# A change to a kernel

A Trainium2 kernel in Tile for eight cores. Each change is traced through the code before it is run; then its result is given, and at the end why.

## The inputs

From the reference program:

~~~python
D_MODEL = 1024
BATCH = 1
SEQ = 256
DEPTH = 1
PLE_DIM = 256
ATTN_HEADS = 8
HEAD_DIM = 64
ATTN_WIDTH = ATTN_HEADS * HEAD_DIM
MOBA_BLOCK = 256
MOBA_TOPK = 3
Q_CHUNK = 128
REL_BUCKETS = 32
REL_MAX_DIST = 128
SSM_WIDTH = 512
SSM_GROUP = 16
SSM_GROUPS = SSM_WIDTH // SSM_GROUP
SSM_STATE = 64
DT_MIN = 1e-3
DT_MAX = 1e-1
IN_SIZES = (ATTN_WIDTH, ATTN_WIDTH, ATTN_WIDTH, ATTN_WIDTH,
            SSM_WIDTH, SSM_WIDTH,
            D_MODEL, D_MODEL)
IN_WIDTH = sum(IN_SIZES)
IN_SPLITS = tuple(int(s) for s in np.cumsum(IN_SIZES)[:-1])
DEEPNORM_ALPHA = (2.0 * DEPTH) ** 0.25
DEEPNORM_BETA = (8.0 * DEPTH) ** -0.25
LN_EPS = 1e-5
kernel_name = "moba_s5_gated_hybrid_deepnorm"
_drawn_inputs = setup_float32
def setup_float32(seed: int = 0) -> dict:
    key = jax.random.key(0)
    ks = jax.random.split(key, 20)
    f32 = jnp.float32
    def nrm(k, shape, scale):
        return scale * jax.random.normal(k, shape, f32)
    n = jnp.arange(SSM_STATE, dtype=f32)
    return {
        'x': nrm(ks[0], (BATCH, SEQ, D_MODEL), 1.0),
        'p': nrm(ks[1], (DEPTH, BATCH, SEQ, PLE_DIM), 1.0),
        'w_in': nrm(ks[2], (DEPTH, D_MODEL, IN_WIDTH), D_MODEL ** -0.5),
        'w_attn_proj': nrm(ks[3], (DEPTH, ATTN_WIDTH, D_MODEL), ATTN_WIDTH ** -0.5),
        'w_ssm_proj': nrm(ks[4], (DEPTH, SSM_WIDTH, D_MODEL), SSM_WIDTH ** -0.5),
        'w_out': nrm(ks[5], (DEPTH, D_MODEL, D_MODEL), DEEPNORM_BETA * D_MODEL ** -0.5),
        'ssm_a_re': -0.5 * jnp.exp(nrm(ks[6], (DEPTH, SSM_GROUPS, SSM_STATE), 0.05)),
        'ssm_a_im': math.pi * n + nrm(ks[7], (DEPTH, SSM_GROUPS, SSM_STATE), 0.01),
        'ssm_log_dt': jax.random.uniform(ks[8], (DEPTH, SSM_GROUPS), f32,
                                         math.log(DT_MIN), math.log(DT_MAX)),
        'ssm_b_re': nrm(ks[9], (DEPTH, SSM_GROUPS, SSM_STATE, SSM_GROUP), (2 * SSM_GROUP) ** -0.5),
        'ssm_b_im': nrm(ks[10], (DEPTH, SSM_GROUPS, SSM_STATE, SSM_GROUP), (2 * SSM_GROUP) ** -0.5),
        'ssm_c_re': nrm(ks[11], (DEPTH, SSM_GROUPS, SSM_GROUP, SSM_STATE), SSM_STATE ** -0.5),
        'ssm_c_im': nrm(ks[12], (DEPTH, SSM_GROUPS, SSM_GROUP, SSM_STATE), SSM_STATE ** -0.5),
        'ssm_d': nrm(ks[13], (DEPTH, SSM_WIDTH), 1.0),
        'w_glu': nrm(ks[14], (DEPTH, SSM_WIDTH, 2 * SSM_WIDTH), SSM_WIDTH ** -0.5),
        'w_ple_gate': nrm(ks[15], (DEPTH, D_MODEL, D_MODEL), D_MODEL ** -0.5),
        'w_ple_proj': nrm(ks[16], (DEPTH, PLE_DIM, D_MODEL), PLE_DIM ** -0.5),
        'ln_g': 1.0 + nrm(ks[17], (DEPTH, D_MODEL), 0.02),
        'ln_b': nrm(ks[18], (DEPTH, D_MODEL), 0.02),
        'rel_bias': nrm(ks[19], (REL_BUCKETS, ATTN_HEADS), 0.5),
    }
def setup_float32(seed=0):
    import zlib
    import numpy as np
    out = dict(_drawn_inputs(seed))
    spreads = {}
    factors = {'ssm_a_re': 64.0,
     'ssm_a_im': 64.0,
     'ssm_log_dt': 64.0,
     'ssm_b_re': 64.0,
     'ssm_b_im': 64.0,
     'ssm_c_re': 64.0,
     'ssm_c_im': 64.0,
     'ln_g': 8.237,
     'ln_b': 8.331,
     'rel_bias': 4.79}
    for name, (base, spread) in spreads.items():
        noise = np.random.default_rng([zlib.crc32(name.encode()), seed]).standard_normal(out[name].shape)
        drawn = base * np.exp(spread * noise) if base else spread * noise
        out[name] = __import__('jax').numpy.asarray(drawn.astype(out[name].dtype))
    for name, factor in factors.items():
        out[name] = (out[name] * factor).astype(out[name].dtype)
    return out
def setup_inputs():
    return {k: jnp.asarray(v).astype(jnp.bfloat16) for k, v in setup_float32(0).items()}
~~~

## The kernel

This version passes the check below. Lines that stand in the diff are not repeated here, as marked.

~~~python
import math
import numpy as np
import ml_dtypes
from concourse import mybir
import concourse.bass as bass
BF = mybir.dt.bfloat16
F32 = mybir.dt.float32
AF = mybir.ActivationFunctionType
OP = mybir.AluOpType
AX = mybir.AxisListType
PSUM = bass.MemoryType.PSUM
L = 8
NCH = 256 // L
NL = L + 1
NE = NL + 1
NI = NE + NCH
MAGIC = 12582912.0
NEG = -1.0e30
ALPHA = 2.0 ** 0.25
LN_EPS = 1e-5
GROUPS = [list(range(8))]
def input_shard_spec():
    r = ("core_a", "core_b", "hbm")
    return {
        "w_attn_proj": (None, None, r),
        "w_ssm_proj": (None, None, r),
        "w_out": (None, None, r),
        "w_ple_gate": (None, None, r),
        "w_ple_proj": (None, None, r),
        "ssm_a_re": (None, r, None),
        "ssm_a_im": (None, r, None),
        "ssm_log_dt": (None, r),
        "ssm_b_re": (None, r, None, None),
        "ssm_b_im": (None, r, None, None),
        "ssm_c_re": (None, r, None, None),
        "ssm_c_im": (None, r, None, None),
        "ssm_d": (None, r),
        "ln_g": (None, r),
        "ln_b": (None, r),
    }
def _bucket(d):
    if d < 16:
        return d
    return min(31, 16 + int(math.log(d / 16.0) / math.log(8.0) * 16))
def _onehot():
    oh = np.zeros((33, 384), np.float32)
    for i in range(383):
        dist = 255 - i
        oh[_bucket(dist) if dist >= 0 else 32, i] = 1.0
    return oh.astype(ml_dtypes.bfloat16)
def kernel(tc, ins, outs):
    nc = tc.nc
    out = outs[0]
    oh_d = nc.inline_tensor(_onehot(), name="oh_d")
    with tc.sbuf_pool(name="sb", bufs=1) as sb, tc.tile_pool(name="pw", bufs=1, space=PSUM) as pwp, tc.tile_pool(
        name="ps", bufs=7, space=PSUM
# ... lines 57 to 64 stand in the diff
        ar = T([128, 2], BF, "ar")
        ai = T([128, 2], BF, "ai")
        xs = T([128, 2, 1024], BF, "xs")
        xv = ins["x"].rearrange("o (a p) n -> p (o a) n", p=128)
        s0 = ins["ssm_log_dt"][:, :]
        dma(out=ld[:], in_=s0.to_broadcast([128, 4]))
        dma(out=ai[:], in_=ins["ssm_a_im"].rearrange("o (q h) p -> (o h p) q", h=2))
        dma(out=ar[:], in_=ins["ssm_a_re"].rearrange("o (q h) p -> (o h p) q", h=2))
        dma(out=xs[:, 0], in_=xv[:, 0])
        bri = T([128, 2, 2, 16], BF, "bri")
        pid = nc.sync.partition_id()
        wv = ins["w_in"].rearrange("o (p k) (s n) -> p (o k) s n", p=128, n=512)
        wgv = ins["w_in"].rearrange("o (p k) n -> p (o k) n", p=128)
        wu = T([128, 8, 64], BF, "wu")
        dma(out=wu[:], in_=wv[:, :, 4, bass.ds(64 * pid, 64)])
        dma(out=bri[:, 0], in_=ins["ssm_b_re"].rearrange("o (q h) p c -> (o h p) q c", h=2))
        dma(out=bri[:, 1], in_=ins["ssm_b_im"].rearrange("o (q h) p c -> (o h p) q c", h=2))
# ... lines 82 to 87 stand in the diff
        def heat(n, N=512):
            for _ in range(n):
                PE.matmul(pwarm[:, 0:N], warm[:, 0:128], warm[:, 0:N], start=True, stop=True)
        wsm = T([1, 2], F32, "wsm")
        def preload(f):
            S.activation(wsm[:, 0:1], warm[0:1, 0:1], f)
        preload(AF.Exp)
        pidv = nc.vector.partition_id()
        V.memset(xs[0:1, 1, 0:1], 0.0)
        S.dma_start(out=xs[:, 1], in_=xv[:, 1])
        off2 = T([128, 2, NI], F32, "off2")
        V.memset(off2[:, 0], 0.25)
        V.memset(off2[:, 1], 0.0)
        epst = T([128, 1], F32, "epst")
# ... lines 102 to 108 stand in the diff
        z2 = T([128, 4, 224], BF, "z2")
        V.memset(z2[:], 0.0)
        rho = T([128, 2, 2, NCH], F32, "rho")
        V.memset(rho[:], 0.0)
        idxs = T([128, 2, NI], F32, "idxs")
        G.iota(idxs[:, :, 0:NE], pattern=[[0, 2], [1, NE]], base=0, channel_multiplier=0, allow_small_or_imprecise_dtypes=True)
        G.iota(idxs[:, :, NE:], pattern=[[0, 2], [L, NCH]], base=L, channel_multiplier=0, allow_small_or_imprecise_dtypes=True)
        ident_t = T([128, 128], BF, "ident_t")
        G.memset(ident_t[:], 1.0)
        G.affine_select(out=ident_t[:], in_=ident_t[:], pattern=[[-1, 128]], compare_op=OP.is_equal, fill=0.0, base=0, channel_multiplier=1)
        ident = ident_t[:]
        G.memset(rb[32:33, :], NEG)
        nid = T([128, 128], BF, "nid")
        G.tensor_scalar(out=nid[:], in0=ident, scalar1=-1.0, scalar2=None, op0=OP.mult)
        anti_t = T([128, 128], BF, "anti_t")
        G.memset(anti_t[:], 1.0)
        G.affine_select(out=anti_t[:], in_=anti_t[:], pattern=[[1, 128]], compare_op=OP.is_equal, fill=0.0, base=-127, channel_multiplier=1)
        anti = anti_t[:]
        G.tensor_copy(
            out=z2[:, :, 96:128].rearrange("p g (e c) -> p g e c", e=2),
            in_=ident.rearrange("p (e g c) -> p g e c", e=2, g=4),
        )
        def win(t, sec):
            dma(out=t, in_=wv[:, :, sec, bass.ds(64 * pid, 64)])
        wqk = T([128, 8, 2, 64], BF, "wqk")
        wz = T([128, 8, 2, 64], BF, "wz")
        wvv = T([128, 8, 64], BF, "wvv")
        wg = T([128, 2, 8, 128], BF, "wg")
        wglu = T([128, 4, 2, 64], BF, "wglu")
        wat = T([128, 4, 128], BF, "wat")
        wss = T([128, 4, 128], BF, "wss")
        wpg = T([128, 8, 128], BF, "wpg")
        dsk = T([64, 1], BF, "dsk")
        win(wqk[:, :, 0], 0)
        win(wqk[:, :, 1], 1)
        win(wz[:, :, 1], 5)
        win(wz[:, :, 0], 3)
        for s in range(2):
            dma(
# ... lines 148 to 163 stand in the diff
        mx = T([128, 2, 128], BF, "mx")
        mxg = [T([128, 8, 128], BF, f"mxg{h}") for h in range(2)]
        st = [T([128, 6], F32, f"st{h}") for h in range(2)]
        stg = [T([128, 8, 6], F32, f"stg{h}") for h in range(2)]
        yo = [T([128, 128], BF, f"yo{h}") for h in range(2)]
        yog = [T([128, 8, 128], BF, f"yog{h}") for h in range(2)]
        with tc.collective(
            replica_groups=GROUPS,
            shared_outs=[t[:] for t in [*ogg, *gyg, *y2g, *mxg, *stg, *yog]],
            sems=12,
        ) as cc:
            nsem = [0]
            def exchange(dst, src, pat, **sizes):
                s = cc.sems[nsem[0]]
                nsem[0] += 1
                inc = cc.remote_dma_broadcast_einops(dst, src, remote_sem=s, repeat=pat, sizes=sizes or None)
# ... lines 180 to 186 stand in the diff
                S.activation(dt[64 * h : 64 * h + 64], ld[64 * h : 64 * h + 64, h::2], AF.Exp)
            lr = T([128, 2], F32, "lr")
            tt = T([128, 2], F32, "tt")
            mag = T([128, 2, NE], F32, "mag")
            tn = T([128, 2, 2, NI], F32, "tn")
            rn = T([128, 2, 2, NI], F32, "rn")
            fr_ = T([128, 2, 2, NI], F32, "fr_")
            trig = T([128, 2, 2, NI], F32, "trig")
            den = T([128, 2], F32, "den")
            den2 = T([128, 2], F32, "den2")
            den3 = T([128, 2], F32, "den3")
            rden = T([128, 2], F32, "rden")
            iv = T([128, 2, 2], F32, "iv")
            V.tensor_tensor(out=lr[:], in0=dt[:], in1=ar[:], op=OP.mult)
            V.scalar_tensor_tensor(out=tt[:], in0=dt[:], scalar=1.0 / (2 * math.pi), in1=ai[:], op0=OP.mult, op1=OP.mult)
            V.tensor_tensor(out=den[:], in0=ar[:], in1=ar[:], op=OP.mult)
            V.tensor_tensor(out=den2[:], in0=ai[:], in1=ai[:], op=OP.mult)
            for q in range(2):
                S.activation(mag[:, q], idxs[:, 0, 0:NE], AF.Exp, scale=lr[:, q : q + 1])
            preload(AF.Sin)
            V.scalar_tensor_tensor(out=tn[:, 0], in0=idxs[:], scalar=tt[:, 0:1], in1=off2[:], op0=OP.mult, op1=OP.add)
            V.scalar_tensor_tensor(out=tn[:, 1], in0=idxs[:], scalar=tt[:, 1:2], in1=off2[:], op0=OP.mult, op1=OP.add)
            V.tensor_tensor(out=den3[:], in0=den[:], in1=den2[:], op=OP.add)
            V.tensor_scalar(out=rn[:], in0=tn[:], scalar1=MAGIC, scalar2=MAGIC, op0=OP.add, op1=OP.subtract)
            V.reciprocal(out=rden[:], in_=den3[:])
            V.tensor_tensor(out=fr_[:], in0=tn[:], in1=rn[:], op=OP.subtract)
            V.tensor_tensor(out=iv[:, 0], in0=ar[:], in1=rden[:], op=OP.mult)
            V.tensor_tensor(out=iv[:, 1], in0=ai[:], in1=rden[:], op=OP.mult)
# ... lines 215 to 221 stand in the diff
            def xcopy(eng, a, b):
                o = xT[:, 4 * b : 4 * b + 4, 128 * a : 128 * a + 128]
                i_ = pts[a][b][:, 0:512].rearrange("p (k t) -> p k t", k=4)
                if eng is S:
                    S.copy(o, i_)
# ... lines 227 to 234 stand in the diff
            wp = T([128, 4, 2, L, 16], BF, "wp")
            for n, (b_, e_) in enumerate(((0, 0), (1, 1), (1, 0), (0, 1))):
                V.tensor_tensor(
                    out=wp[:, n],
                    in0=bri[:, b_].unsqueeze(2).to_broadcast([128, 2, L, 16]),
# ... lines 240 to 245 stand in the diff
            ep = T([128, 3, 2, NL], F32, "ep")
            G.tensor_tensor(out=dl[:], in0=E[:, :, :, 1:], in1=E[:, :, :, 0:NL], op=OP.subtract)
            G.tensor_tensor(out=g1[:], in0=dl[:], in1=iv[:, 0].unsqueeze(2).unsqueeze(3).to_broadcast([128, 2, 2, NL]), op=OP.mult)
            G.tensor_tensor(out=g2[:], in0=dl[:], in1=iv[:, 1].unsqueeze(2).unsqueeze(3).to_broadcast([128, 2, 2, NL]), op=OP.mult)
            G.tensor_tensor(out=ep[:, 0], in0=g1[:, :, 0], in1=g2[:, :, 1], op=OP.add)
            G.tensor_tensor(out=ep[:, 1], in0=g1[:, :, 1], in1=g2[:, :, 0], op=OP.subtract)
# ... lines 252 to 274 stand in the diff
                    PE.matmul(
                        pc[64 * e : 64 * e + 64, ri * 64 : ri * 64 + 64],
                        cri[:, ri],
                        ident[0:64, 0:64],
                        start=True,
                        stop=True,
# ... lines 281 to 294 stand in the diff
                    PE.matmul(
                        p8[:, g * NCH : g * NCH + NCH],
                        z2[:, g, 96 - 16 * l : 224 - 16 * l],
                        u2[:, 7 - l :: 8],
                        start=(l == 0),
                        stop=(l == L - 2),
                    )
            w1 = T([128, 2, 2, 128], BF, "w1")
            u8 = T([128, 4, NCH], BF, "u8")
            pcv = pc[:, 0:128].rearrange("p (r q h c) -> p r q h c", r=2, q=2, h=2)
# ... lines 305 to 319 stand in the diff
                    for h in range(2):
                        PE.matmul(
                            pS[64 * h : 64 * h + 64, (ri * 2 + q) * NCH : (ri * 2 + q + 1) * NCH],
                            w1[:, ri, q, 64 * h : 64 * h + 64],
                            u8[:, 2 * q + h],
                            start=True,
# ... lines 326 to 353 stand in the diff
            r2 = T([128, 2, 2, NCH], F32, "r2")
            sr = T([128, 2, 2, NCH], F32, "sr")
            gg = T([128, 2, 2, NCH], F32, "gg")
            V.tensor_tensor(out=r1[:], in0=pSv, in1=cosb, op=OP.mult)
            V.tensor_tensor(out=r2[:], in0=pSv[:, ::-1], in1=spm[:], op=OP.mult)
            V.tensor_tensor(out=sr[:], in0=r1[:], in1=r2[:], op=OP.add)
            V.tensor_tensor_scan(
                out=gg[:].rearrange("p r q k -> p (r q k)"),
                data0=rho[:].rearrange("p r q k -> p (r q k)"),
                data1=sr[:].rearrange("p r q k -> p (r q k)"),
                initial=0.0,
                op0=OP.mult,
                op1=OP.add,
            )
            h1 = T([128, 2, 2, NCH], F32, "h1")
            h2 = T([128, 2, 2, NCH], F32, "h2")
            hh = T([128, 2, 2, NCH], BF, "hh")
            V.tensor_tensor(out=h1[:], in0=gg[:], in1=cosb, op=OP.mult)
# ... lines 372 to 447 stand in the diff
            pr = [T([128, 128], BF, "pr0"), T([128, 256], BF, "pr1")]
            rs = [T([128, 1], F32, "rs0"), T([128, 1], F32, "rs1")]
            for h in range(2):
# ... lines 451 to 459 stand in the diff
            for h in range(2):
                for s in (1, 0):
                    for k in range(4):
                        PE.matmul(
                            pgl[h][64:128, s * 128 : s * 128 + 128], wglu[:, k, s], gyg[h][:, k], start=(k == 0), stop=(k == 3), tile_position=(0, 64)
                        )
            for h in range(2):
# ... lines 467 to 479 stand in the diff
            pin = T([128, 2, 256], BF, "pin")
            xo = T([128, 2, 128], BF, "xo")
            wo = T([128, 8, 128], BF, "wo")
            lg = T([128, 128], BF, "lg")
            lb = T([128, 128], BF, "lb")
            G.memset(wpg[0:1, 0, 0:1], 0.0)
            dma(out=wpg[:], in_=ins["w_ple_gate"].rearrange("o (p k) n -> p (o k) n", p=128))
            dma(out=pin[:], in_=ins["p"].rearrange("o b (a q) n -> q (o b a) n", q=128))
# ... lines 488 to 494 stand in the diff
            S.activation(tgh[:], pgs[:, 0:256], AF.Tanh, scale=0.5)
            tgs = T([128, 256], F32, "tgs")
            G.tensor_scalar(out=tgs[:], in0=tgh[:], scalar1=0.25, scalar2=0.25, op0=OP.mult, op1=OP.add)
            pga = P("pga")
            for k in range(8):
                PE.matmul(pga[:, 0:256], wg[:, 0, k], xT[:, k], start=(k == 0), stop=(k == 7))
            po = [P("po0"), P("po1")]
            for h in range(2):
                n = 128 * (h + 1)
                V.tensor_copy(out=prT[:, 128 * h : 128 * h + n], in_=ppt[h][:, 0:n])
                PE.matmul(po[h][0:64, 0:128], vs[:, 0], prT[:, 128 * h : 128 * h + 128], start=True, stop=(h == 0))
                if h == 1:
                    PE.matmul(po[h][0:64, 0:128], vs[:, 1], prT[:, 256:384], start=False, stop=True)
                V.tensor_tensor(out=og[:, h], in0=po[h][0:64, 0:128], in1=sz[0:64, 128 * h : 128 * h + 128], op=OP.mult)
# ... lines 509 to 564 stand in the diff
                V.scalar_tensor_tensor(out=nrm[:, h], in0=pre[:, h], scalar=mv[:, h, 0:1], in1=lg[:], op0=OP.subtract, op1=OP.mult)
                V.reciprocal(out=rstd[:, h : h + 1], in_=sd[:, h : h + 1])
                V.scalar_tensor_tensor(out=yo[h][:], in0=nrm[:, h], scalar=rstd[:, h : h + 1], in1=lb[:], op0=OP.mult, op1=OP.add)
                exchange(yog[h][:], yo[h][:], "R p n -> S p R n")
                dma(out=ov[:, h], in_=yog[h][:].rearrange("p r n -> p (r n)"))
~~~

## The check

Each version is built for the chip and then run in the instruction-level simulator with its race detector on. The run must end, and the outputs must be finite and agree with the reference within bounds. A version can fail by a data race, a semaphore race, a deadlock, NaN or inf, wrong values, a read of memory that it has not written, or a refusal by the build. The simulator fills memory that was never written with NaN and refuses most reads of bytes that still belong to an earlier tile. Tile gives a tile its slot at its first write; tiles of one tag take their slots in the order in which the code first writes them, while other ready work may be reordered; a deadlock over slots is found when the kernel is built.

## Change 1, to the kernel above

~~~diff
--- before.py
+++ after.py
@@ -53,12 +53,12 @@
     out = outs[0]
     oh_d = nc.inline_tensor(_onehot(), name="oh_d")
     with tc.sbuf_pool(name="sb", bufs=1) as sb, tc.tile_pool(name="pw", bufs=1, space=PSUM) as pwp, tc.tile_pool(
-        name="ps", bufs=7, space=PSUM
+        name="ps", bufs=12, space=PSUM
     ) as pp, tc.manual_schedule():
         def T(shape, dt, name):
             return sb.tile(shape, dt, name=name)
-        def P(name, dt=F32, n=512):
-            return pp.tile([128, n], dt, name=name, tag="ps")
+        def P(name, dt=F32):
+            return pp.tile([128, 256 if dt == F32 else 512], dt, name=name, tag="ps")
         V, S, G, PE = nc.vector, nc.scalar, nc.gpsimd, nc.tensor
         dma = nc.sync.dma_start
         ld = T([128, 4], BF, "ld")
@@ -82,9 +82,11 @@
         cri = T([64, 2, 64], BF, "cri")
         rb = T([33, 8], BF, "rb")
         onehot = T([33, 384], BF, "onehot")
+        dma(out=onehot[:], in_=oh_d[:, :])
         warm = T([128, 512], BF, "warm")
         V.memset(warm[:], 0.0)
         pwarm = pwp.tile([128, 512], F32, name="pwarm")
+        pb = pwp.tile([128, 512], F32, name="pb")
         def heat(n, N=512):
             for _ in range(n):
                 PE.matmul(pwarm[:, 0:N], warm[:, 0:128], warm[:, 0:N], start=True, stop=True)
@@ -102,7 +104,7 @@
         V.memset(epst[:], 4 * LN_EPS)
         ct = T([128, 2, 2, 32], F32, "ct")
         V.memset(ct[:], 0.0)
-        kt = T([64, L, 2, 32], BF, "kt")
+        kt = T([128, 4, 2, 2, 32], BF, "kt")
         V.memset(kt[:], 0.0)
         bmk = T([128, 2, 2, 32], BF, "bmk")
         V.memset(bmk[:], 0.0)
@@ -148,16 +150,15 @@
                 out=wglu[:, :, s],
                 in_=ins["w_glu"].rearrange("o (p k) (s n) -> p (o k) s n", p=128, s=2)[:, :, s, bass.ds(64 * pid, 64)],
             )
-        dma(out=rb[0:32, :], in_=ins["rel_bias"][:, :])
+        dma(out=dsk[:], in_=ins["ssm_d"].rearrange("o c -> c o"))
         win(wvv[:], 2)
-        dma(out=onehot[:], in_=oh_d[:, :])
+        tz = T([128, 256], BF, "tz")
+        db = T([1, 383], BF, "db")
         dma(out=wss[:], in_=ins["w_ssm_proj"].rearrange("o (p k) n -> p (o k) n", p=128))
-        dma(out=wg[:, 1], in_=wgv[:, :, bass.ds(4096 + 128 * pid, 128)])
-        dma(out=wat[:], in_=ins["w_attn_proj"].rearrange("o (p k) n -> p (o k) n", p=128))
         HS = ((0, 128), (128, 256))
         og = T([64, 2, 128], BF, "og")
         ogg = [T([128, 4, 128], BF, f"ogg{h}") for h in range(2)]
-        gy = T([64, 2, 128], BF, "gy")
+        gy = T([128, 128], BF, "gy")
         gyg = [T([128, 4, 128], BF, f"gyg{h}") for h in range(2)]
         y2 = T([128, 2, 128], BF, "y2")
         y2g = [T([128, 4, 128], BF, f"y2g{h}") for h in range(2)]
@@ -180,7 +181,7 @@
                 cc.wait_inc(s, inc, acquire=[dst])
             G.dma_start(out=cri[:, 0], in_=ins["ssm_c_re"].rearrange("o g c p -> (o g c) p"))
             G.dma_start(out=cri[:, 1], in_=ins["ssm_c_im"].rearrange("o g c p -> (o g c) p"))
-            G.dma_start(out=dsk[:], in_=ins["ssm_d"].rearrange("o c -> c o"))
+            G.dma_start(out=rb[0:32, :], in_=ins["rel_bias"][:, :])
             heat(7)
             dt = T([128, 2], F32, "dt")
             for h in range(2):
@@ -215,7 +216,7 @@
             S.activation(trig[:], fr_[:], AF.Sin, scale=6.283185)
             xT = T([128, 8, 256], BF, "xT")
             heat(4, 128)
-            pts = [[P(f"xt{a}{b}", BF, 1024) for b in range(2)] for a in range(2)]
+            pts = [[P(f"xt{a}{b}", BF) for b in range(2)] for a in range(2)]
             for a in range(2):
                 for kk in range(8):
                     PE.transpose(pts[a][kk // 4][:, (kk % 4) * 128 : (kk % 4) * 128 + 128], xs[:, a, kk::8], ident)
@@ -227,8 +228,11 @@
                 else:
                     eng.tensor_copy(out=o, in_=i_)
             xcopy(V, 0, 0)
-            xcopy(S, 0, 1)
+            xcopy(V, 0, 1)
             xcopy(S, 1, 0)
+            spm = T([128, 2, 2, NCH], F32, "spm")
+            S.copy(spm[:, 0], trig[:, :, 1, NE:])
+            S.activation(spm[:, 1], trig[:, :, 1, NE:], AF.Copy, scale=-1.0)
             E = T([128, 2, 2, NE], F32, "E")
             V.tensor_tensor(out=E[:], in0=trig[:, :, :, 0:NE], in1=mag[:].unsqueeze(2).to_broadcast([128, 2, 2, NE]), op=OP.mult)
             xcopy(V, 1, 1)
@@ -240,6 +244,7 @@
                     in1=E[:, :, e_, 0:L].unsqueeze(3).to_broadcast([128, 2, L, 16]),
                     op=OP.mult,
                 )
+            G.tensor_copy(out=rho[:, :, :, 1:], in_=mag[:, :, L : L + 1].unsqueeze(1).to_broadcast([128, 2, 2, NCH - 1]))
             dl = T([128, 2, 2, NL], F32, "dl")
             g1 = T([128, 2, 2, NL], F32, "g1")
             g2 = T([128, 2, 2, NL], F32, "g2")
@@ -252,23 +257,25 @@
             G.tensor_tensor(out=ep[:, 2], in0=g2[:, :, 0], in1=g1[:, :, 1], op=OP.subtract)
             for h in range(2):
                 G.tensor_copy(out=bmk[64 * h : 64 * h + 64, :, :, 16 * h : 16 * h + 16], in_=bri[64 * h : 64 * h + 64])
-            pu = P("pu")
             u2 = T([128, 256], BF, "u2")
-            V.memset(u2[64:128, 0:1], 0.0)
+            pu0 = P("pu0")
+            pu1 = [P("pu1a"), P("pu1b")]
             for a in range(2):
                 for k in range(8):
                     for e in range(2):
+                        t = pu0 if a == 0 else pu1[e]
                         PE.matmul(
-                            pu[64 * e : 64 * e + 64, a * 128 : a * 128 + 128],
+                            t[64 * e : 64 * e + 64, 0:128],
                             wu[:, k],
                             xT[:, k, a * 128 : a * 128 + 128],
                             start=(k == 0),
                             stop=(k == 7),
                             tile_position=(0, 64 * e),
                         )
-                S.copy(u2[0:64, a * 128 : a * 128 + 128], pu[0:64, a * 128 : a * 128 + 128])
-                n = 128 - a
-                S.copy(u2[64:128, a * 128 + 1 : a * 128 + 1 + n], pu[64:128, a * 128 : a * 128 + n])
+            S.copy(u2[0:64, 0:128], pu0[0:64, 0:128])
+            S.copy(u2[64:128, 1:129], pu0[64:128, 0:128])
+            V.tensor_copy(out=u2[0:64, 128:256], in_=pu1[0][0:64, 0:128])
+            S.copy(u2[64:128, 129:256], pu1[1][64:128, 0:127])
             pc = P("pc")
             for ri in range(2):
                 for e in range(2):
@@ -281,14 +288,11 @@
                         tile_position=(0, 64 * e),
                     )
             pw = [P("pw0"), P("pw1")]
-            def w1t(ri):
+            for ri in range(2):
                 for q in range(2):
                     o = pw[ri][:, q * 128 : q * 128 + 128]
                     PE.matmul(o, wp[:, 2 * ri, q].rearrange("p l c -> p (l c)"), ident, start=True, stop=False)
                     PE.matmul(o, wp[:, 2 * ri + 1, q].rearrange("p l c -> p (l c)"), nid[:] if ri == 0 else ident, start=False, stop=True)
-            w1t(0)
-            heat(4, 128)
-            w1t(1)
             p8 = P("p8")
             for g in range(4):
                 for l in range(0, L, 2):
@@ -305,15 +309,15 @@
             for h in range(2):
                 S.copy(ct[64 * h : 64 * h + 64, 0, :, 16 * h : 16 * h + 16], pcv[64 * h : 64 * h + 64, 0, :, h])
                 S.activation(ct[64 * h : 64 * h + 64, 1, :, 16 * h : 16 * h + 16], pcv[64 * h : 64 * h + 64, 1, :, h], AF.Copy, scale=-1.0)
-            V.tensor_copy(out=w1[:, 0].rearrange("p q s -> p (q s)"), in_=pw[0][:, 0:256])
-            S.copy(w1[:, 1].rearrange("p q s -> p (q s)"), pw[1][:, 0:256])
+            for ri in range(2):
+                S.copy(w1[:, ri].rearrange("p q s -> p (q s)"), pw[ri][:, 0:256])
             S.copy(u8[:].rearrange("p g k -> p (g k)"), p8[:, 0:128])
-            spm = T([128, 2, 2, NCH], F32, "spm")
-            S.copy(rho[:, :, :, 1:], mag[:, :, L : L + 1].unsqueeze(1).to_broadcast([128, 2, 2, NCH - 1]))
-            S.copy(spm[:, 0], trig[:, :, 1, NE:])
-            S.activation(spm[:, 1], trig[:, :, 1, NE:], AF.Copy, scale=-1.0)
             preload(AF.Gelu)
-            heat(6, 128)
+            pqk = P("pqk")
+            def qk(ks):
+                for k in ks:
+                    PE.matmul(pqk[:, 0:256], wqk[:, k].rearrange("p s n -> p (s n)"), xT[:, k], start=(k == 0), stop=(k == 7))
+            qk(range(4))
             pS = P("pS")
             for ri in range(2):
                 for q in range(2):
@@ -326,28 +330,34 @@
                             stop=True,
                             tile_position=(0, 64 * h),
                         )
-            pqk = P("pqk")
-            for k in range(8):
-                PE.matmul(pqk[:, 0:256], wqk[:, k].rearrange("p s n -> p (s n)"), xT[:, k], start=(k == 0), stop=(k == 7))
+            qk(range(4, 8))
             qT = T([64, 256], BF, "qT")
             kT = T([64, 256], BF, "kT")
             S.activation(qT[:], pqk[0:64, 0:256], AF.Copy, scale=0.125)
             S.copy(kT[:], pqk[64:128, 0:256])
             ca = T([128, 4, NL, 2, 32], BF, "ca")
-            def cprod(eng, n, l0, l1):
+            def cprod(eng, n):
                 c_, e_ = ((0, 0), (1, 1), (0, 2), (1, 0))[n]
                 eng.tensor_tensor(
-                    out=ca[:, n, l0:l1],
-                    in0=ct[:, c_].unsqueeze(1).to_broadcast([128, l1 - l0, 2, 32]),
-                    in1=ep[:, e_, :, l0:l1].rearrange("p q l -> p l q").unsqueeze(3).to_broadcast([128, l1 - l0, 2, 32]),
+                    out=ca[:, n],
+                    in0=ct[:, c_].unsqueeze(1).to_broadcast([128, NL, 2, 32]),
+                    in1=ep[:, e_].rearrange("p q l -> p l q").unsqueeze(3).to_broadcast([128, NL, 2, 32]),
                     op=OP.mult,
                 )
-            cprod(V, 0, 0, NL)
-            cprod(G, 1, 0, NL)
-            cprod(G, 3, 0, NL)
-            cprod(V, 2, 0, NL)
+            cprod(V, 0)
+            cprod(G, 1)
+            cprod(G, 3)
+            cprod(V, 2)
             dd = T([64, 64], BF, "dd")
             G.tensor_tensor(out=dd[:], in0=ident[0:64, 0:64], in1=dsk[:].to_broadcast([64, 64]), op=OP.mult)
+            rbh = T([33, 8], BF, "rbh")
+            V.tensor_copy(out=rbh[:, 0:1], in_=rb[:, bass.ds(pidv, 1)])
+            PE.matmul(pb[0:1, 0:383], rbh[:, 0:1], onehot[:, 0:383], start=True, stop=True)
+            S.copy(db[:], pb[0:1, 0:383])
+            sdb = db[0:1, 0:1]
+            dma(out=tz[:], in_=bass.AP(sdb.tensor, sdb.offset, [sdb.ap[0], (1, 128), (1, 256)]))
+            dma(out=wg[:, 1], in_=wgv[:, :, bass.ds(4096 + 128 * pid, 128)])
+            dma(out=wat[:], in_=ins["w_attn_proj"].rearrange("o (p k) n -> p (o k) n", p=128))
             cosb = trig[:, :, 0, NE:].unsqueeze(1).to_broadcast([128, 2, 2, NCH])
             pSv = pS[:, 0:128].rearrange("p (r q k) -> p r q k", r=2, q=2)
             r1 = T([128, 2, 2, NCH], F32, "r1")
@@ -372,76 +382,97 @@
             V.tensor_tensor(out=h2[:], in0=gg[:, ::-1], in1=spm[:], op=OP.mult)
             V.tensor_tensor(out=hh[:], in0=h1[:], in1=h2[:], op=OP.subtract)
             pz = P("pz")
-            for k in range(8):
-                PE.matmul(pz[:, 0:256], wz[:, k].rearrange("p s n -> p (s n)"), xT[:, k], start=(k == 0), stop=(k == 7))
+            def zz(ks):
+                for k in ks:
+                    PE.matmul(pz[:, 0:256], wz[:, k].rearrange("p s n -> p (s n)"), xT[:, k], start=(k == 0), stop=(k == 7))
+            zz(range(4))
+            pk = [P("pk0"), P("pk1")]
+            for n in range(4):
+                for m in range(2):
+                    for q in range(2):
+                        r0 = 64 * m + 32 * q
+                        PE.matmul(
+                            pk[m][r0 : r0 + 32, 32 * (1 - m) : 256].rearrange("p (l c) -> p l c", c=32),
+                            bmk[:, n // 2, q],
+                            ca[:, n, 0 : 7 + m, q],
+                            start=(n == 0),
+                            stop=False,
+                            tile_position=(0, r0),
+                            skip_group_check=True,
+                        )
+            for m in range(2):
+                for q in range(2):
+                    r0 = 64 * m + 32 * q
+                    PE.matmul(
+                        pk[m][r0 : r0 + 32, 32 * (1 - m) : 32 * (2 - m)],
+                        ident[0:64, 32 * q : 32 * q + 32],
+                        dd[:, 32 * q : 32 * q + 32],
+                        start=False,
+                        stop=True,
+                        tile_position=(0, r0),
+                        skip_group_check=True,
+                    )
+            ktv = kt[:].rearrange("p s e q c -> p (s e) q c")
+            for m in range(2):
+                for q in range(2):
+                    r0 = 64 * m + 32 * q
+                    o = ktv[r0 : r0 + 32, 1 - m :, q]
+                    i_ = pk[m][r0 : r0 + 32, 32 * (1 - m) : 256].rearrange("p (l c) -> p l c", c=32)
+                    if m == 1:
+                        S.copy(o, i_)
+                    else:
+                        V.tensor_copy(out=o, in_=i_)
+            zz(range(4, 8))
+            heat(4, 128)
+            py = P("py")
+            yv = py[:, 0:128].rearrange("c (k i) -> c k i", i=4)
+            PE.matmul(py[:, 0:128], warm[:, 0:128], warm[:, 0:128], start=True, stop=False, skip_group_check=True)
+            for n in (0, 1, 3, 2):
+                for i in range(4):
+                    for e in range(2):
+                        for q in range(2):
+                            r0 = 64 * e + 32 * q
+                            PE.matmul(
+                                yv[r0 : r0 + 32, 1:, i],
+                                ca[:, n, 2 * i + e + 1, q],
+                                hh[:, n // 2, q, 0 : NCH - 1],
+                                start=False,
+                                stop=False,
+                                tile_position=(0, r0),
+                                skip_group_check=True,
+                            )
+            uv = u2[:].rearrange("c (k j) -> c k j", j=L)
+            for s in range(4):
+                PE.matmul(
+                    yv[:, :, s:],
+                    kt[:, s].rearrange("p e q c -> p (e q c)"),
+                    uv[:, :, 1 : L - 2 * s : 2],
+                    start=False,
+                    stop=(s == 3),
+                    skip_group_check=True,
+                )
             thz = T([128, 256], F32, "thz")
             S.activation(thz[:], pz[:, 0:256], AF.Tanh, scale=0.5)
-            rbh = T([33, 8], BF, "rbh")
-            V.tensor_copy(out=rbh[:, 0:1], in_=rb[:, bass.ds(pidv, 1)])
-            pb = P("pb")
-            PE.matmul(pb[0:1, 0:383], rbh[:, 0:1], onehot[:, 0:383], start=True, stop=True)
-            db = T([1, 383], BF, "db")
-            S.copy(db[:], pb[0:1, 0:383])
-            tz = T([128, 256], BF, "tz")
-            sdb = db[0:1, 0:1]
-            dma(out=tz[:], in_=bass.AP(sdb.tensor, sdb.offset, [sdb.ap[0], (1, 128), (1, 256)]))
-            pk = [P("pk0"), P("pk1")]
-            for n in range(4):
-                for q in range(2):
-                    PE.matmul(
-                        pk[q][32 * q : 32 * q + 32, 0 : L * 32].rearrange("p (l c) -> p l c", c=32),
-                        bmk[:, n // 2, q],
-                        ca[:, n, 0:L, q],
-                        start=(n == 0),
-                        stop=(n == 3),
-                        tile_position=(0, 32 * q),
-                    )
-            V.tensor_copy(out=kt[0:32, :, 0], in_=pk[0][0:32, 0 : L * 32].rearrange("p (l c) -> p l c", c=32))
-            S.copy(kt[32:64, :, 1], pk[1][32:64, 0 : L * 32].rearrange("p (l c) -> p l c", c=32))
-            py = P("py")
-            yv = py[0:64, 0:256].rearrange("c (k j) -> c k j", j=L)
-            uv = u2[0:64, :].rearrange("c (k j) -> c k j", j=L)
-            PE.matmul(py[0:64, 0:256], dd[:], u2[0:64, :], start=True, stop=False, skip_group_check=True)
-            for n in (0, 1, 3, 2):
-                for i in range(L):
-                    for q in range(2):
-                        PE.matmul(
-                            yv[32 * q : 32 * q + 32, 1:, i],
-                            ca[:, n, i + 1, q],
-                            hh[:, n // 2, q, 0 : NCH - 1],
-                            start=False,
-                            stop=False,
-                            tile_position=(0, 32 * q),
-                            skip_group_check=True,
-                        )
-            for l in range(L):
-                PE.matmul(
-                    yv[:, :, l:],
-                    kt[:, l].rearrange("p q c -> p (q c)"),
-                    uv[:, :, 0 : L - l],
-                    start=False,
-                    stop=(l == L - 1),
-                    skip_group_check=True,
-                )
             sz = T([128, 256], F32, "sz")
             V.scalar_tensor_tensor(out=sz[:], in0=thz[:], scalar=1.0, in1=pz[:, 0:256], op0=OP.add, op1=OP.mult)
-            for h, (a, b) in enumerate(HS):
-                S.activation(gy[:, h], py[0:64, a:b], AF.Gelu)
-                exchange(gyg[h][:], gy[:, h], "R (p k) t -> S (R p) k t", k=4)
+            S.activation(gy[:], py[:, 0:128], AF.Gelu)
+            for e in range(2):
+                exchange(gyg[e][:], gy[64 * e : 64 * e + 64, :], "R (p k) t -> S (R p) k t", k=4)
             preload(AF.Exp)
             G.memset(wg[0:1, 0, 0, 0:1], 0.0)
             dma(out=wg[:, 0], in_=wgv[:, :, bass.ds(3072 + 128 * pid, 128)])
-            pv = P("pv")
-            for a in range(2):
-                for k in range(8):
-                    PE.matmul(pv[:, a * 64 : a * 64 + 64], xT[:, k, a * 128 : a * 128 + 128], wvv[:, k], start=(k == 0), stop=(k == 7))
-            vs = T([128, 2, 64], BF, "vs")
-            V.tensor_copy(out=vs[:].rearrange("p a d -> p (a d)"), in_=pv[:, 0:128])
             pl = [P("pl0"), P("pl1")]
             PE.matmul(pl[0][:, 0:128], qT[:, 0:128], kT[:, 0:128], start=True, stop=False)
             PE.matmul(pl[0][:, 0:128], anti, tz[:, 128:256], start=False, stop=True)
             PE.matmul(pl[1][:, 0:256], qT[:, 128:256], kT[:], start=True, stop=False)
             PE.matmul(pl[1][:, 0:256], anti, tz[:], start=False, stop=True)
+            pv = P("pv")
+            for a in range(2):
+                for k in range(8):
+                    PE.matmul(pv[:, a * 64 : a * 64 + 64], xT[:, k, a * 128 : a * 128 + 128], wvv[:, k], start=(k == 0), stop=(k == 7))
+            pgs = P("pgs")
+            for k in range(8):
+                PE.matmul(pgs[:, 0:256], wg[:, 1, k], xT[:, k], start=(k == 0), stop=(k == 7))
             nm = T([128, 2], F32, "nm")
             sm = T([128, 2], F32, "sm")
             ex = [T([128, 128], BF, "ex0"), T([128, 256], BF, "ex1")]
@@ -451,9 +482,8 @@
                 n = 128 * (h + 1)
                 V.reduce_max(out=nm[:, h : h + 1], in_=pl[h][:, 0:n], axis=AX.X, negate=True)
                 S.activation(ex[h][:], pl[h][:, 0:n], AF.Exp, bias=nm[:, h : h + 1], accum_out=sm[:, h : h + 1])
-            pgs = P("pgs")
-            for k in range(8):
-                PE.matmul(pgs[:, 0:256], wg[:, 1, k], xT[:, k], start=(k == 0), stop=(k == 7))
+            vs = T([128, 2, 64], BF, "vs")
+            V.tensor_copy(out=vs[:].rearrange("p a d -> p (a d)"), in_=pv[:, 0:128])
             tb = T([128, 2, 128], F32, "tb")
             az = T([128, 2, 128], F32, "az")
             pgl = [P("pgl0"), P("pgl1")]
@@ -467,13 +497,13 @@
                 V.reciprocal(out=rs[h][:], in_=sm[:, h : h + 1])
                 V.tensor_scalar(out=pr[h][:], in0=ex[h][:], scalar1=rs[h][:], scalar2=0.5, op0=OP.mult, op1=OP.mult)
             prT = T([128, 384], BF, "prT")
-            ppt = [P("ppt0", BF, 1024), P("ppt1", BF, 1024)]
+            ppt = [P("ppt0", BF), P("ppt1", BF)]
             for h in range(2):
                 for i in range(h + 1):
                     PE.transpose(ppt[h][:, i * 128 : i * 128 + 128], pr[h][:, i * 128 : i * 128 + 128], ident)
             for h in range(2):
                 S.activation(tb[64:128, h], pgl[h][64:128, 128:256], AF.Tanh, scale=0.5)
-                V.tensor_tensor(out=az[64:128, h], in0=pgl[h][64:128, 0:128], in1=sz[64:128, 128 * h : 128 * h + 128], op=OP.mult)
+                V.tensor_tensor(out=az[64:128, h], in0=pgl[h][64:128, 0:128], in1=sz[64:128, h::2], op=OP.mult)
                 V.scalar_tensor_tensor(out=y2[64:128, h], in0=tb[64:128, h], scalar=1.0, in1=az[64:128, h], op0=OP.add, op1=OP.mult)
                 exchange(y2g[h][:], y2[64:128, h], "R (p k) t -> S (R p) k t", k=4)
             wpp = T([128, 2, 128], BF, "wpp")
@@ -488,7 +518,7 @@
             dma(out=wpp[:], in_=ins["w_ple_proj"].rearrange("o (p k) n -> p (o k) n", p=128))
             G.memset(wo[0:1, 0, 0:1], 0.0)
             dma(out=wo[:], in_=ins["w_out"].rearrange("o (p k) n -> p (o k) n", p=128))
-            dma(out=xo[:], in_=xv[:, :, bass.ds(128 * pid, 128)])
+            dma(out=xo[:], in_=ins["x"].rearrange("o (p e) n -> p (o e) n", e=2)[:, :, bass.ds(128 * pid, 128)])
             dma(out=lg[:], in_=ins["ln_g"][0:1, :].to_broadcast([128, 128]))
             dma(out=lb[:], in_=ins["ln_b"][0:1, :].to_broadcast([128, 128]))
             tgh = T([128, 256], F32, "tgh")
@@ -509,56 +539,55 @@
                 exchange(ogg[h][:], og[:, h], "R (p k) t -> S (R p) k t", k=4)
             tga = T([128, 256], F32, "tga")
             S.activation(tga[:], pga[:, 0:256], AF.Tanh, scale=0.5)
-            mya = T([128, 2, 128], F32, "mya")
+            mya = T([128, 256], F32, "mya")
             mys = T([128, 2, 128], F32, "mys")
-            pya = P("pya")
-            pys = P("pys")
+            pya = [P("pya0"), P("pya1")]
+            pys = [P("pys0"), P("pys1")]
+            for h in range(2):
+                for k in range(4):
+                    PE.matmul(pys[h][:, 0:128], wss[:, k], y2g[h][:, k], start=(k == 0), stop=(k == 3))
+                V.tensor_tensor(out=mys[:, h], in0=pys[h][:, 0:128], in1=tgs[:, h::2], op=OP.mult)
             for h, (a, b) in enumerate(HS):
                 for k in range(4):
-                    PE.matmul(pya[:, a:b], wat[:, k], ogg[h][:, k], start=(k == 0), stop=(k == 3))
-                V.scalar_tensor_tensor(out=mya[:, h], in0=tga[:, a:b], scalar=1.0, in1=pya[:, a:b], op0=OP.add, op1=OP.mult)
-                for k in range(4):
-                    PE.matmul(pys[:, a:b], wss[:, k], y2g[h][:, k], start=(k == 0), stop=(k == 3))
-                V.tensor_tensor(out=mys[:, h], in0=pys[:, a:b], in1=tgs[:, a:b], op=OP.mult)
-                V.tensor_tensor(out=mx[:, h], in0=mys[:, h], in1=mya[:, h], op=OP.add)
+                    PE.matmul(pya[h][:, 0:128], wat[:, k], ogg[h][:, k], start=(k == 0), stop=(k == 3))
+                V.scalar_tensor_tensor(out=mya[:, a:b], in0=tga[:, a:b], scalar=1.0, in1=pya[h][:, 0:128], op0=OP.add, op1=OP.mult)
+            for h in range(2):
+                V.tensor_tensor(out=mx[:, h], in0=mys[:, h], in1=mya[:, h::2], op=OP.add)
                 exchange(mxg[h][:], mx[:, h], "R (p k) t -> S (R p) k t", k=8)
-            ppg = P("ppg")
-            for a in range(2):
+            ppg = [P("ppg0"), P("ppg1")]
+            tp = T([128, 2, 128], F32, "tp")
+            for e in range(2):
                 for k in range(8):
-                    PE.matmul(ppg[:, a * 128 : a * 128 + 128], xT[:, k, a * 128 : a * 128 + 128], wpg[:, k], start=(k == 0), stop=(k == 7))
-            tp = T([128, 256], F32, "tp")
-            S.activation(tp[:], ppg[:, 0:256], AF.Tanh, scale=0.5)
+                    PE.matmul(ppg[e][:, 0:128], xT[:, k, e::2], wpg[:, k], start=(k == 0), stop=(k == 7))
+                S.activation(tp[:, e], ppg[e][:, 0:128], AF.Tanh, scale=0.5)
             preload(AF.Sqrt)
             pT = T([128, 2, 256], BF, "pT")
-            ppx = P("ppx", BF, 1024)
+            ppx = P("ppx", BF)
             for k in range(2):
                 for a in range(2):
                     PE.transpose(ppx[:, k * 256 + a * 128 : k * 256 + a * 128 + 128], pin[:, a, k::2], ident)
             V.tensor_copy(out=pT[:].rearrange("p k t -> p (k t)"), in_=ppx[:, 0:512])
-            for a in range(2):
+            ppj = [P("ppj0"), P("ppj1")]
+            pe2 = T([128, 2, 128], F32, "pe2")
+            base = T([128, 2, 128], F32, "base")
+            for e in range(2):
                 for k in range(2):
-                    PE.matmul(
-                        ppg[:, 256 + a * 128 : 256 + a * 128 + 128], pT[:, k, a * 128 : a * 128 + 128], wpp[:, k], start=(k == 0), stop=(k == 1)
-                    )
-            pe2 = T([128, 256], F32, "pe2")
-            V.scalar_tensor_tensor(out=pe2[:], in0=tp[:], scalar=1.0, in1=ppg[:, 256:512], op0=OP.add, op1=OP.mult)
-            base = T([128, 256], F32, "base")
-            V.scalar_tensor_tensor(
-                out=base[:], in0=xo[:].rearrange("p a n -> p (a n)"), scalar=2.0 * ALPHA, in1=pe2[:], op0=OP.mult, op1=OP.add
-            )
+                    PE.matmul(ppj[e][:, 0:128], pT[:, k, e::2], wpp[:, k], start=(k == 0), stop=(k == 1))
+                V.scalar_tensor_tensor(out=pe2[:, e], in0=tp[:, e], scalar=1.0, in1=ppj[e][:, 0:128], op0=OP.add, op1=OP.mult)
+                V.scalar_tensor_tensor(out=base[:, e], in0=xo[:, e], scalar=2.0 * ALPHA, in1=pe2[:, e], op0=OP.mult, op1=OP.add)
             pre = T([128, 2, 128], F32, "pre")
             for h in range(2):
                 pmo = P(f"pmo{h}")
                 for k in range(8):
                     PE.matmul(pmo[:, 0:128], mxg[h][:, k], wo[:, k], start=(k == 0), stop=(k == 7))
-                V.tensor_tensor(out=pre[:, h], in0=pmo[:, 0:128], in1=base[:, 128 * h : 128 * h + 128], op=OP.add)
+                V.tensor_tensor(out=pre[:, h], in0=pmo[:, 0:128], in1=base[:, h], op=OP.add)
                 V.bn_stats(out=st[h][:], in_=pre[:, h])
                 exchange(stg[h][:], st[h][:], "R p f -> S p R f")
             mv = T([128, 2, 2], F32, "mv")
             sd = T([128, 2], F32, "sd")
             rstd = T([128, 2], F32, "rstd")
             nrm = T([128, 2, 128], F32, "nrm")
-            ov = out.rearrange("o (a p) n -> p (o a) n", p=128)
+            ov = out.rearrange("o (p e) n -> p (o e) n", e=2)
             for h in range(2):
                 V.bn_aggr(out=mv[:, h], in_=stg[h][:].rearrange("p r f -> p (r f)"))
                 S.activation(sd[:, h : h + 1], mv[:, h, 1:2], AF.Sqrt, bias=epst[:])
~~~

### Trace

1. Hunks in order.
- Pool `ps`: `bufs` goes 7 to 12, and each `P` tile shrinks from 2 KiB to 1 KiB per partition. `pb` moves to pool `pw`.
- The `onehot`, `dsk`, `rb`, `wg[:, 1]` and `wat` loads move. `tz` and `db` are created earlier.
- `kt` becomes `[128, 4, 2, 2, 32]` and `gy` becomes `[128, 128]`.
- `spm` and `rho` are filled earlier, `rho` now on GpSimd.
- `pu` becomes `pu0`, `pu1a`, `pu1b`, and the memset of `u2[64:128, 0:1]` goes.
- `pqk` and `pz` are accumulated in two halves. `pk`, `kt` and `py` are rebuilt on even and odd tokens.
- `gy`, `y2`, `mys`, `mx`, `ppg`, `ppj`, `base`, `xo` and `ov` take the parity layout.

2. Space in PSUM. An F32 tile has 256 × 4 = 1024 bytes and a BF tile 512 × 2 = 1024 bytes. Twelve slots take 12288 bytes. `pwarm` and `pb` take 2 × 2048 = 4096. The sum is 16384, exactly the partition. The old sum was 7 × 2048 + 2048 = 16384. This holds if slots are packed by their own bytes. If each slot were rounded to a bank, 14 banks would be asked of 8 and the build would refuse. The printed lines contain no rounding, so this is the largest open risk.

3. Do all uses fit 1 KiB? `pts` uses columns 0:512 in BF, `ppx` 0:512 in BF, and `ppt` at most 256. The F32 users stop at 256: `pqk`, `pz`, `pk`, `pgl`, `pga`, `pl[1]`. `pb[0:1, 0:383]` needs 1532 bytes, and it has a full bank of its own. No access crosses a slot.

4. With two tiles in a bank, could `start=True` in one clear the written-bits of an open group in the other? The Trainium skill's PSUM page says the clear covers the bank and the written quadrants. Slots taken in turn give xt 0–3, pu0 4, pu1a 5, pu1b 6, pc 7, pw0 8, pw1 9, p8 10, pqk 11, pS 0, pz 1, pk0 2, pk1 3, py 4. `pqk` is open while `pS` starts: slots 11 and 0 are banks 5 and 0. `pz` is open while `pk` starts: slots 1 and 2/3 are banks 0 and 1. `pk0` writes rows 0–63 and `pk1` rows 64–127, so shared banks still have different quadrants. `pu1a` and `pu1b` likewise split quadrants. On this assignment no open group is cleared; another assignment would need separate proof.

5. Bank conflict: `S.copy(u2[0:64, 0:128], pu0...)` may be ready while PE writes `pu1a`, slots 4 and 5 of one bank. Dependencies under Tile are kept at bank level, which would order the pair. Whether that spans two tiles is not in the printed lines; it remains a residual risk.

6. The removed memset: is `u2[64:128, 0]` read unwritten? The copies write columns 1:129 and 129:256. Readers: `u2[:, 7 - l :: 8]` with l = 0, 2, 4, 6 begins at 7, 5, 3, 1, and `uv[:, :, 1 : L - 2 * s : 2]` takes only odd j. Column 0 is even. No read reaches it.

7. The convolution. Lower u2 rows hold u[t], upper rows u[t−1]. At s = 0, i' = 0, j = 1: lower is u[8k+1], upper u[8k]. Output (i, e) is time 8k+2i+e, so with i = s+i' the lower lag is 2s+e−1 and the upper lag 2s+e. For m = 0 `ktv[..., 1:, q]` gets lags 0..6 from `ca[:, n, 0:7]`, 7 × 32 = 224 columns at 32:256. For m = 1 slots 0..7 get lags 0..7. Slot 0 of the lower half stays zero from the memset. At s = 3 one column goes to i = 3. Lag 0 gets D at `32 * (1 - m)`, inside the n = 0 group whose bits are set. The algebra matches.

8. State term: `ca` index 2i+e+1 runs 1..8 below NL = 9, on `hh[..., 0 : NCH - 1]` into `yv[..., 1:, i]`, 31 columns each. The zero matmul from `warm` sets the bits of all 128 rows × 128 columns, so every later term adds.

9. Parity downstream. `gy[64 * e ...]` carries tokens 2n+e; `gyg[e]` feeds `pgl[e]`; `sz[64:128, h::2]` and `tgs[:, h::2]` have 128 matching tokens. `pya[h]` is still by halves with `tga[:, a:b]`, and `mya[:, h::2]` converts it after both halves are written. `xT[:, k, e::2]`, `pT[:, k, e::2]`, `xo` and `ov` by `(p e)` all put token 2p+e on row p. The layout closes end to end.

10. Semaphores: 2 exchanges each for gyg, y2g, ogg, mxg, stg, yog make 12, matching `sems=12`. Sources keep 64 × 128 elements for `gy`.

11. Moved reads. `rb[0:32]` is loaded on GpSimd before `rbh`; row 32 was memset. `onehot` precedes `pb`. The `tz` DMA waits on `db`, and `wg[:, 1]` and `wat` queue behind it, but `rbh` → `pb` → `db` needs none of those two loads, so no cycle. `dsk` arrives before `dd`. `rho` keeps its zero at column 0 and GpSimd touches only SBUF. `pl` reads `tz` after its load in the code, and `pgs` follows `wg[:, 1]`.

12. Weighing. Index work closes everywhere. The riskiest new access is the half-bank slot sharing; the exact 16384-byte sum and the `pqk`/`pS` and `pz`/`pk` separation support it. A build refusal on PSUM space would come first if it fails, then a bank conflict. The forecast is a pass, with moderate confidence.

Verdict before the run: it passes the check (chance of passing: 60 in 100).

### Result

The version was refused by the build.

~~~text
ValueError: Not enough space for pool "ps" with 24 kb per partition, max_allocated=0 in MemoryType.PSUM. There was 6 banks left
Pool allocated at kernel.py:66
~~~

## Trying a fix

Step 2's bank-rounding case is the fault: `bufs=12` at 2 KiB gives the message's 24 kb for `ps`, while `pwarm` and `pb` leave its 6 banks of 8. Six slots keep `pb` apart; at most five `ps` tiles overlap in code order.

~~~diff
--- before.py
+++ after.py
@@ -54,5 +54,5 @@
     oh_d = nc.inline_tensor(_onehot(), name="oh_d")
     with tc.sbuf_pool(name="sb", bufs=1) as sb, tc.tile_pool(name="pw", bufs=1, space=PSUM) as pwp, tc.tile_pool(
-        name="ps", bufs=12, space=PSUM
+        name="ps", bufs=6, space=PSUM
     ) as pp, tc.manual_schedule():
         def T(shape, dt, name):
~~~

Six rounded slots take 12 KiB and the two `pw` tiles 4 KiB, exactly PSUM. The new risk is a slot deadlock: the fullest points are `pgs`, `pgl0`, `pgl1`, `ppt0`, `ppt1`, then `ppt0`, `ppt1`, `pga`, `po0`, `po1`, five each. Whole banks also remove the shared-bank cases of steps 4 and 5. A second fault in the parity rewrite could still have been hidden by the refusal, but its indices close. A pass is likely. Chance of passing: 80 in 100.

The patched version passed the check.

The pass confirms that six whole-bank slots fit and suffice; the patched version was not run on a chip. The patch cures the fault for the check and gives up the twelve slots; the smaller tiles in `P` save nothing and may stay. The forecast's second "five each" is false: `ppt0` has its last read before `po0` is written, and `po0` before `po1`, so three overlap there.

## Why change 1 failed

The allocator pads a PSUM slot to whole 2 KiB banks, however small the tile, and separately named tiles without a shared tag in a pool with `bufs=1` take a slot each. The Trainium skill's PSUM page gives 8 banks per partition. Before the change `bufs=7` stood beside `pwarm` alone in `pw`, 7 + 1 = 8 banks, so the same rule was met.

On a chip. The build refuses this version, so no program exists and nothing reaches a chip.

The trace in hindsight. Step 2 named the cause and left it as an open risk, because "The printed lines contain no rounding". The trace then went on as if slots were packed by bytes, though allocation goes by the allocator's rule and not by anything the kernel prints. The exact sum of 16384 bytes, which step 12 counts in favour of a pass, was therefore no support.

Steps 4 and 5 rest on the same false premise: no two of these tiles that are live together share a bank, so "slots 11 and 0 are banks 5 and 0" describes nothing. The risk that step 5 left open between `pu0` and `pu1a` is absent from the patched version, where each slot is a whole bank. The index work in steps 6 to 9 and the 12 semaphores of step 10 agree with the code, and these lines stand in the patched version, which passed.

To carry over. When a change shrinks PSUM tiles and raises `bufs`, count slots in whole banks over all the open PSUM pools, with `bufs` slots for each tag (a tile's name where no tag is given), and compare with 8. A total in bytes that fits does not settle it.
